# A change to a kernel

A Trainium2 kernel in Tile for eight cores. Each change is traced through the code before it is run; then its result is given, and at the end why.

## The inputs

From the reference program:

~~~python
D_MODEL = 1024
BATCH = 1
SEQ = 2048
DEPTH = 1
D_MIX = D_MODEL
HEAD_DIM = 64
ATTN_WIDTH = D_MIX // 2
ATTN_HEADS = ATTN_WIDTH // HEAD_DIM
CONV_DIM = D_MIX - ATTN_WIDTH
CONV_GROUPS = 8
CONV_K = 3
D_FF = 2816
BLOCK_Q = 128
EPS = 1e-6
N_MOD = 6
IN_SPLITS = (ATTN_WIDTH, 2 * ATTN_WIDTH, 3 * ATTN_WIDTH, 3 * ATTN_WIDTH + ATTN_HEADS,
             3 * ATTN_WIDTH + ATTN_HEADS + CONV_DIM, 3 * ATTN_WIDTH + ATTN_HEADS + 2 * CONV_DIM)
D_IN = 3 * ATTN_WIDTH + ATTN_HEADS + 3 * CONV_DIM
kernel_name = "hymba_fox_shortconv_convffn_adaln"
_drawn_inputs = setup_float32
def setup_float32(seed: int = 0) -> dict:
    key = jax.random.key(0)
    ks = jax.random.split(key, 16)
    f32 = jnp.float32
    nrm = lambda k, shape, std: jax.random.normal(k, shape, f32) * std
    return {
        "x": nrm(ks[0], (BATCH, SEQ, D_MODEL), 1.0),
        "c": nrm(ks[1], (BATCH, D_MODEL), 1.0),
        "w_ada": nrm(ks[2], (DEPTH, D_MODEL, N_MOD * D_MODEL), 0.5 * D_MODEL ** -0.5),
        "b_ada": nrm(ks[3], (DEPTH, N_MOD * D_MODEL), 0.02),
        "norm1_g": 1.0 + nrm(ks[4], (DEPTH, D_MODEL), 0.02),
        "w_in": nrm(ks[5], (DEPTH, D_MODEL, D_IN), D_MODEL ** -0.5),
        "b_forget": jax.random.uniform(ks[6], (DEPTH, ATTN_HEADS), f32, 1.0, 4.0),
        "q_norm_g": 1.0 + nrm(ks[7], (DEPTH, HEAD_DIM), 0.02),
        "k_norm_g": 1.0 + nrm(ks[8], (DEPTH, HEAD_DIM), 0.02),
        "conv_mix_w": nrm(ks[9], (DEPTH, CONV_K, CONV_DIM), CONV_K ** -0.5),
        "w_out": nrm(ks[10], (DEPTH, D_MIX, D_MODEL), D_MIX ** -0.5),
        "norm2_g": 1.0 + nrm(ks[11], (DEPTH, D_MODEL), 0.02),
        "w_up": nrm(ks[12], (DEPTH, D_MODEL, 2 * D_FF), D_MODEL ** -0.5),
        "ffn_conv_w": nrm(ks[13], (DEPTH, CONV_K, 2 * D_FF), CONV_K ** -0.5),
        "w_down": nrm(ks[14], (DEPTH, D_FF, D_MODEL), D_FF ** -0.5),
    }
def setup_float32(seed=0):
    import zlib
    import numpy as np
    out = dict(_drawn_inputs(seed))
    spreads = {}
    factors = {'norm1_g': 6.038,
     'q_norm_g': 200.0,
     'k_norm_g': 200.0,
     'norm2_g': 63.172,
     'b_forget': 57.136}
    for name, (base, spread) in spreads.items():
        noise = np.random.default_rng([zlib.crc32(name.encode()), seed]).standard_normal(out[name].shape)
        drawn = base * np.exp(spread * noise) if base else spread * noise
        out[name] = __import__('jax').numpy.asarray(drawn.astype(out[name].dtype))
    for name, factor in factors.items():
        out[name] = (out[name] * factor).astype(out[name].dtype)
    return out
def setup_inputs():
    return {k: jnp.asarray(v).astype(jnp.bfloat16) for k, v in setup_float32(0).items()}
~~~

## The kernel

This version passes the check below.

~~~python
import itertools
import numpy as np
import concourse.bass as bass
import concourse.tile as tile
from concourse import mybir
BF = mybir.dt.bfloat16
F32 = mybir.dt.float32
ACT = mybir.ActivationFunctionType
ALU = mybir.AluOpType
AX = mybir.AxisListType
GROUPS = [list(range(8))]
EPS = 1e-6
NEG = -1e30
NF = 22
NA = 4
def input_shard_spec():
    return {}
def kernel(tc, ins, outs):
    nc = tc.nc
    V, S, G, PE = nc.vector, nc.scalar, nc.gpsimd, nc.tensor
    pid = nc.partition_id()
    out = outs[0]
    x = ins["x"][0]
    w_in = ins["w_in"][0]
    w_up = ins["w_up"][0]
    w_down = ins["w_down"][0]
    w_out = ins["w_out"][0]
    S.preload_act_table_set("natural_log_exp_and_others")
    with (
        tc.sbuf_pool(name="wts", bufs=1) as wp,
        tc.sbuf_pool(name="keep", bufs=1) as kp,
        tc.psum_pool(name="ps", bufs=2) as pp,
    ):
        NB = [6, 6, 6, 4]
        RO = 73728
        R1 = RO + 16384
        wr = wp.tile([128, 8, 385], BF, name="wr", offset=RO)
        xt = [wp.tile([128, 1024], BF, name=f"xt{p}", offset=RO + 6176 + 2048 * p) for p in range(2)]
        xsend = [wp.tile([128, 4, 128], BF, name=f"xsend{p}", offset=RO + 10272 + 1024 * p) for p in range(4)]
        wada = [
            wp.tile([128, 8, 256], BF, name="wadaA", offset=R1 + 32768),
            wp.tile([128, 8, 512], BF, name="wadaB", offset=R1 + 32768 + 4096),
        ]
        XTh = [wp.tile([128, 8, 4, 128], BF, name=f"XT{p}", offset=R1 + 8192 * p) for p in range(4)]
        def XT(p, k, sl):
            return XTh[2 * p + k // 4][:, sl, k % 4, :]
        ident = kp.tile([128, 128], BF, name="ident")
        M1 = kp.tile([128, 512], F32, name="M1")
        M2 = kp.tile([128, 128], BF, name="M2")
        U = kp.tile([128, 128], F32, name="U")
        onesf = kp.tile([128, 128], F32, name="onesf")
        ones = kp.tile([128, 128], BF, name="ones")
        bones = kp.tile([128, 128], BF, name="bones")
        onesd = kp.tile([128, 128], BF, name="onesd")
        V.memset(ones[:], 1.0)
        V.memset(onesd[:], 1.0 / 1024)
        V.memset(onesf[:], 1.0)
        V.memset(bones[:], 0.0)
        V.memset(bones[0:64, 0:64], 1.0)
        V.memset(bones[64:128, 64:128], 1.0)
        G.affine_select(out=ident[:], in_=ones[:], pattern=[[-1, 128]], compare_op=ALU.is_equal, fill=0.0, base=0, channel_multiplier=1)
        V.memset(M1[:], 0.0)
        V.memset(M2[:], 0.0)
        G.affine_select(out=M2[:], in_=M2[:], pattern=[[1, 128]], compare_op=ALU.is_ge, fill=NEG, base=0, channel_multiplier=-1)
        G.affine_select(out=M1[:, 384:512], in_=M1[:, 384:512], pattern=[[-1, 128]], compare_op=ALU.is_ge, fill=NEG, base=0, channel_multiplier=1)
        G.affine_select(out=U[:], in_=onesf[:], pattern=[[1, 128]], compare_op=ALU.is_ge, fill=0.0, base=0, channel_multiplier=-1)
        mods1 = kp.tile([128, 8, 2], F32, name="mods1")
        mods2 = kp.tile([128, 8, 4], F32, name="mods2")
        m1f = mods1[:].rearrange("p r j -> p (r j)")
        m2f = mods2[:].rearrange("p r j -> p (r j)")
        xTr = [kp.tile([128, 8, 130], BF, name=f"xTr{p}") for p in range(2)]
        mixs = [kp.tile([128, 8, 130], BF, name=f"mixs{p}") for p in range(2)]
        mixr = [kp.tile([128, 8, 130], BF, name=f"mixr{p}") for p in range(2)]
        pvA = kp.tile([128, 22], F32, name="pvA")
        pvB = kp.tile([128, 14], F32, name="pvB")
        a1 = kp.tile([128, 8], F32, name="a1")
        a2 = kp.tile([128, 8], F32, name="a2")
        fcf = kp.tile([128, 3, 44], F32, name="fcf")
        epst = kp.tile([128, 1], F32, name="epst")
        V.memset(epst[:], EPS)
        with tc.sbuf_pool(name="ph1", bufs=1) as p1:
            SC = wp.tile([128, 10, 512], BF, name="SC", offset=49152)
            xh = SC[0:4, 8:10, :].rearrange("p a b -> p (a b)")
            xhat = [SC[:, 4 + 2 * p:6 + 2 * p, :].rearrange("p a b -> p (a b)") for p in range(2)]
            ws = p1.tile([128, 8, 385], BF, name="ws")
            prA = p1.tile([22, 128], BF, name="prA")
            prB = p1.tile([14, 128], BF, name="prB")
            V.memset(prB[:], 0.0)
            nc.scalar.dma_start(out=xt[1][:], in_=x[bass.ds(pid * 128 + 1024, 128), :])
            wa4 = ins["w_ada"][0].rearrange("(k p) f -> p k f", p=128)
            bada = ins["b_ada"][0]
            nc.sync.dma_start(out=xt[0][:], in_=x[bass.ds(pid * 128, 128), :])
            nc.sync.dma_start(out=wada[0][:], in_=wa4[:, :, bass.ds(pid * 256, 256)])
            nc.sync.dma_start(out=prA[0:8, :], in_=ins["c"][0].rearrange("(k p) -> k p", p=128))
            nc.sync.dma_start(out=prA[8:16, :], in_=ins["norm1_g"][0].rearrange("(k p) -> k p", p=128))
            nc.sync.dma_start(out=prA[16:18, :], in_=bada[bass.ds(pid * 256, 256)].rearrange("(j p) -> j p", p=128))
            nc.sync.dma_start(out=prA[18:22, :], in_=bada[bass.ds(pid * 512 + 2048, 512)].rearrange("(j p) -> j p", p=128))
            hmt = nc.inline_tensor(np.concatenate([np.zeros((1, 128)), np.ones((7, 128))]).astype(np.float32), name="hmt")
            hrow = p1.tile([1, 128], F32, name="hrow")
            G.dma_start(out=prB[9:10, 0:64], in_=ins["q_norm_g"][0:1, :])
            G.dma_start(out=prB[9:10, 64:128], in_=ins["k_norm_g"][0:1, :])
            G.dma_start(out=prB[8:9, 0:1], in_=ins["b_forget"][0:1, bass.ds(pid, 1)])
            G.dma_start(out=prB[10:13, 0:64], in_=ins["conv_mix_w"][0][:, bass.ds(pid * 64, 64)])
            G.dma_start(out=prB[0:8, :], in_=ins["norm2_g"][0].rearrange("(k p) -> k p", p=128))
            w3 = w_in.rearrange("(k p) f -> p k f", p=128)
            segs = [(0, 0, 64), (512, 64, 64), (2568, 128, 64), (1544, 192, 64), (1024, 256, 64), (2056, 320, 64)]
            for src, dst, n in segs[:4]:
                nc.sync.dma_start(out=wr[:, :, dst:dst + n], in_=w3[:, :, bass.ds(pid * 64 + src, n)])
            nc.sync.dma_start(out=wr[:, :, 384:385], in_=w3[:, :, bass.ds(pid + 1536, 1)])
            for src, dst, n in segs[4:]:
                nc.sync.dma_start(out=wr[:, :, dst:dst + n], in_=w3[:, :, bass.ds(pid * 64 + src, n)])
            ppa = pp.tile([128, 22], BF, name="ppa", tag="m", bufs=2)
            PE.transpose(ppa[:], prA[:], ident[0:22, 0:22])
            V.tensor_copy(pvA[:], ppa[:])
            ce = p1.tile([128, 8], F32, name="ce")
            cact = p1.tile([128, 8], BF, name="cact")
            S.activation(out=ce[:], in_=pvA[:, 0:8], func=ACT.Exp, scale=-1.0)
            V.tensor_scalar(out=ce[:], in0=ce[:], scalar1=1.0, scalar2=None, op0=ALU.add)
            V.reciprocal(ce[:], ce[:])
            V.tensor_tensor(out=cact[:], in0=ce[:], in1=pvA[:, 0:8], op=ALU.mult)
            def xprep(p):
                sqa = SC[:, 2 * p, :]
                sqb = SC[:, 2 * p + 1, :]
                ss = p1.tile([128, 2], F32, name="ss", bufs=2)
                S.activation(out=sqa, in_=xt[p][:, 0:512], func=ACT.Square, accum_out=ss[:, 0:1])
                V.tensor_tensor_reduce(
                    out=sqb, in0=xt[p][:, 512:1024], in1=xt[p][:, 512:1024], scale=1.0 / 1024, scalar=EPS,
                    op0=ALU.mult, op1=ALU.add, accum_out=ss[:, 1:2],
                )
                S.activation(out=ss[:, 0:1], in_=ss[:, 0:1], func=ACT.Ln, scale=1.0 / 1024, bias=ss[:, 1:2])
                S.activation(out=ss[:, 0:1], in_=ss[:, 0:1], func=ACT.Exp, scale=-0.5)
                for h in range(2):
                    V.tensor_scalar(out=xhat[p][:, 512 * h:512 * h + 512], in0=xt[p][:, 512 * h:512 * h + 512], scalar1=ss[:, 0:1], scalar2=None, op0=ALU.mult)
                    pt = pp.tile([128, 512], BF, name="pt", tag="s", bufs=3)
                    for k in range(4):
                        PE.transpose(pt[:, k * 128:k * 128 + 128], xhat[p][:, 512 * h + k * 128:512 * h + k * 128 + 128], ident[:])
                    xs2 = xsend[2 * p + h][:].rearrange("p k f -> p (k f)")
                    if h == 0:
                        S.activation(out=xs2, in_=pt[:], func=ACT.Copy)
                    else:
                        V.tensor_copy(xs2, pt[:])
            wub = [wp.tile([128, 8, 2, 768], BF, name=f"wub{b}", offset=24576 * b) for b in range(3)]
            wu4 = w_up.rearrange("(k p) (h f) -> p k h f", p=128, h=2)
            modl = [p1.tile([128, 2], F32, name="modl1"), p1.tile([128, 4], F32, name="modl2")]
            def ada(g, j0, n):
                pm = pp.tile([128, 512], F32, name="pm", tag="m", bufs=2)
                for j in range(n):
                    for k in range(8):
                        PE.matmul(pm[:, j:j + 1], wada[g][:, k, j * 128:j * 128 + 128], cact[:, k:k + 1], start=(k == 0), stop=(k == 7))
                V.tensor_tensor(out=modl[g][:], in0=pm[:, 0:n], in1=pvA[:, 16 + j0:16 + j0 + n], op=ALU.add)
            bias = p1.tile([128, 3], F32, name="bias")
            zb = p1.tile([128, 1], F32, name="zb")
            dg = p1.tile([64, 3, 64], BF, name="dg")
            gqf = p1.tile([128, 1], F32, name="gqf")
            sh1 = p1.tile([128, 8], BF, name="sh1")
            cc1 = tc.collective(
                replica_groups=GROUPS, shared_outs=[XTh[0][:], XTh[1][:], XTh[2][:], XTh[3][:], mods1[:], mods2[:]], sems=6
            )
            cc = cc1.__enter__()
            if True:
                def send(i, dst, src, pat):
                    return i, dst, cc.remote_dma_broadcast_einops(dst, src, remote_sem=cc.sems[i], repeat=pat)
                def land(h):
                    cc.wait_inc(cc.sems[h[0]], h[2], acquire=[h[1]])
                PX = "R p k f -> S p R k f"
                ada(0, 0, 2)
                h0 = send(0, mods1[:], modl[0][:], "R p j -> S p R j")
                xprep(0)
                h1 = send(1, XTh[0][:], xsend[0][:], PX)
                h2_ = send(2, XTh[1][:], xsend[1][:], PX)
                land(h0)
                V.scalar_tensor_tensor(out=a1[:], in0=m1f[:, 8:16], scalar=1.0, in1=pvA[:, 8:16], op0=ALU.add, op1=ALU.mult)
                V.tensor_copy(sh1[:], m1f[:, 0:8])
                for k in range(8):
                    if k % 2:
                        S.activation(out=ws[:, k], in_=wr[:, k], func=ACT.Copy, scale=a1[:, k:k + 1])
                    else:
                        V.tensor_scalar(out=ws[:, k], in0=wr[:, k], scalar1=a1[:, k:k + 1], scalar2=None, op0=ALU.mult)
                xprep(1)
                h3 = send(3, XTh[2][:], xsend[2][:], PX)
                h4 = send(4, XTh[3][:], xsend[3][:], PX)
                land(h1)
                for q in range(2):
                    G.tensor_copy(wada[1][0:1, 4 * q, 0:1], XTh[0][0:1, 0, 0, 0:1])
                    nc.sync.dma_start(out=wada[1][:, 4 * q:4 * q + 4], in_=wa4[:, 4 * q:4 * q + 4, bass.ds(pid * 512 + 2048, 512)])
                land(h2_)
                fcw = p1.tile([44, 3, 128], BF, name="fcw")
                G.tensor_copy(fcw[0:1, 0, 0:1], XTh[1][0:1, 0, 0, 0:1])
                nc.sync.dma_start(out=fcw[:], in_=ins["ffn_conv_w"][0].rearrange("t (j p) -> j t p", p=128))
                ppb = pp.tile([128, 14], BF, name="ppb", tag="m", bufs=2)
                PE.transpose(ppb[:], prB[:], ident[0:14, 0:14])
                V.tensor_copy(pvB[:, 0:13], ppb[:, 0:13])
                pb = pp.tile([128, 512], F32, name="pb", tag="m", bufs=2)
                for m in range(3):
                    for k in range(8):
                        PE.matmul(pb[:, m:m + 1], wr[:, k, m * 128:m * 128 + 128], sh1[:, k:k + 1], start=(k == 0), stop=(k == 7))
                for k in range(8):
                    PE.matmul(pb[0:1, 4:5], sh1[:, k:k + 1], wr[:, k, 384:385], start=(k == 0), stop=(k == 7))
                V.tensor_copy(bias[:], pb[:, 0:3])
                brow = p1.tile([1, 1], F32, name="brow")
                V.tensor_tensor(out=brow[:], in0=pb[0:1, 4:5], in1=pvB[0:1, 8:9], op=ALU.add)
                pb3 = pp.tile([128, 512], F32, name="pb3", tag="m", bufs=2)
                PE.matmul(pb3[:, 0:1], onesf[0:1, :], brow[:], start=True, stop=True)
                V.tensor_copy(zb[:], pb3[:, 0:1])
                for t in range(3):
                    V.tensor_scalar(out=dg[:, t], in0=ident[0:64, 0:64], scalar1=pvB[0:64, 10 + t:11 + t], scalar2=None, op0=ALU.mult)
                V.tensor_scalar(out=gqf[0:64], in0=pvB[0:64, 9:10], scalar1=0.125, scalar2=None, op0=ALU.mult)
                V.tensor_copy(gqf[64:128], pvB[64:128, 9:10])
                land(h3)
                land(h4)
                nc.sync.dma_start(out=hrow[:], in_=hmt[bass.ds(pid, 1), :])
                nc.sync.dma_start(out=xh[0:2, :], in_=x[bass.ds((pid * 128 + 2046) % 2048, 2), :])
                nc.sync.dma_start(out=xh[2:4, :], in_=x[bass.ds(pid * 128 + 1022, 2), :])
                for b in range(3):
                    for h in range(2):
                        for q in range(2):
                            G.tensor_copy(wub[b][0:1, 4 * q, h, 0:1], XTh[3][0:1, 0, 0, 0:1])
                            nc.sync.dma_start(out=wub[b][:, 4 * q:4 * q + 4, h], in_=wu4[:, 4 * q:4 * q + 4, h, 768 * b:768 * b + 768])
            def mods2_exchange():
                ada(1, 2, 4)
                land(send(5, mods2[:], modl[1][:], "R p j -> S p R j"))
                cc1.__exit__(None, None, None)
                V.scalar_tensor_tensor(out=a2[:], in0=m2f[:, 16:24], scalar=1.0, in1=pvB[:, 0:8], op0=ALU.add, op1=ALU.mult)
            def late_setup():
                phm = pp.tile([128, 512], F32, name="phm", tag="m", bufs=2)
                PE.matmul(phm[:, 0:1], hrow[:], onesf[0:1, 0:1], start=True, stop=True)
                V.tensor_copy(pvB[:, 13:14], phm[:, 0:1])
                pfc = pp.tile([128, 3, 44], BF, name="pfc", tag="m", bufs=2)
                for t in range(3):
                    PE.transpose(pfc[:, t, :], fcw[:, t, :], ident[0:44, 0:44])
                V.tensor_copy(fcf[:], pfc[:])
                for p in range(2):
                    ptr = pp.tile([128, 1024], BF, name="ptr", tag="m", bufs=2)
                    for k in range(8):
                        PE.transpose(ptr[:, k * 128:k * 128 + 128], xt[p][:, k * 128:k * 128 + 128], ident[:])
                    V.tensor_copy(xTr[p][:, :, 2:130], ptr[:].rearrange("p (k f) -> p k f", k=8))
                pth = pp.tile([128, 8, 4], BF, name="pth", tag="m", bufs=2)
                for k in range(8):
                    PE.transpose(pth[:, k, :], xh[:, k * 128:k * 128 + 128], ident[0:4, 0:4])
                for p in range(2):
                    V.tensor_copy(xTr[p][:, :, 0:2], pth[:, :, 2 * p:2 * p + 2])
                wout = wp.tile([128, 8, 1024], BF, name="wout", offset=RO)
                for half in range(2):
                    nc.sync.dma_start(
                        out=wout[64 * half:64 * half + 64],
                        in_=w_out[512 * half:512 * half + 512, :].rearrange("(r p) f -> p r f", p=64),
                    )
                return wout
            QA = p1.tile([128, 2048], BF, name="QA")
            KA = p1.tile([128, 2048], BF, name="KA")
            VB = p1.tile([128, 16, 132], BF, name="VB")
            PR = p1.tile([64, 2050], BF, name="PR")
            FG = p1.tile([128, 16], F32, name="FG")
            PF = p1.tile([128, 17], F32, name="PF")
            G.memset(QA[64:128, :], 0.0)
            G.memset(KA[64:128, :], 0.0)
            G.memset(KA[64:67, :], 1.0)
            G.memset(QA[96:99, :], 1.0)
            G.memset(VB[:, :, 64:66], 1.0)
            G.memset(PR[:, 0:2], 0.0)
            G.memset(PF[:, 0:1], 0.0)
            G.memset(mixs[0][:, 0, 0:2], 0.0)
            def split(src, n, name, terms):
                sp = p1.tile([128, n, terms], BF, name="sp" + name, bufs=4)
                V.tensor_copy(sp[:, :, 0], src)
                if terms == 2:
                    V.tensor_tensor(out=sp[:, :, 1], in0=src, in1=sp[:, :, 0], op=ALU.subtract)
                    return sp
                r = p1.tile([128, n], F32, name="r" + name, bufs=2)
                V.tensor_tensor(out=r[:], in0=src, in1=sp[:, :, 0], op=ALU.subtract)
                V.tensor_copy(sp[:, :, 1], r[:])
                V.tensor_tensor(out=sp[:, :, 2], in0=r[:], in1=sp[:, :, 1], op=ALU.subtract)
                return sp
            def rows(sp, n, terms, dst):
                pr = pp.tile([128, 512], F32, name="prow", tag="m", bufs=2)
                for t in range(n):
                    PE.matmul(pr[0:terms, t * 128:t * 128 + 128], sp[:, t, :], ident[:], start=True, stop=True)
                S.activation(out=dst, in_=pr[0:terms, 0:128 * n], func=ACT.Copy)
            def qk_mm(c, lo, hi, acc, ms=(0, 1)):
                p, s0 = c // 2, 4 * (c % 2)
                for m in ms:
                    for k in range(lo, hi):
                        PE.matmul(acc[m][:], ws[:, k, 128 * m:128 * m + 128], XT(p, k, slice(s0, s0 + 4)), start=(k == 0), stop=(k == 7))
            def qk_acc(tag, bufs):
                return [pp.tile([128, 512], F32, name=f"pq{m}", tag=tag, bufs=bufs) for m in range(2)]
            def pv_unit(c, t0):
                p, s0 = c // 2, 4 * (c % 2)
                i = 4 * c + t0
                pvg = pp.tile([128, 2, 129], F32, name="pvg", tag="a", bufs=2)
                for t in range(2):
                    for k in range(8):
                        PE.matmul(pvg[:, t, :], XT(p, k, s0 + t0 + t), ws[:, k, 256:385], start=(k == 0), stop=(k == 7))
                S.activation(
                    out=VB[:, i:i + 2, :].rearrange("p t (a b) -> p t a b", a=2)[:, :, :, 0:64],
                    in_=pvg[:, :, 0:128].rearrange("p t (a b) -> p t a b", a=2), func=ACT.Copy,
                )
                S.activation(out=FG[:, i:i + 2], in_=pvg[:, :, 128], func=ACT.Identity, bias=zb[:])
            def z_chain(c):
                z = FG[:, 4 * c:4 * c + 4]
                az = p1.tile([128, 4], F32, name="az", bufs=2)
                lf = p1.tile([128, 4], F32, name="lf", bufs=2)
                V.scalar_tensor_tensor(out=az[:], in0=z, scalar=-1.0, in1=z, op0=ALU.mult, op1=ALU.max)
                S.activation(out=az[:], in_=az[:], func=ACT.Exp, scale=-1.0)
                S.activation(out=az[:], in_=az[:], func=ACT.Ln, bias=1.0)
                V.scalar_tensor_tensor(out=lf[:], in0=z, scalar=0.0, in1=az[:], op0=ALU.min, op1=ALU.subtract)
                V.tensor_tensor_scan(out=PF[:, 4 * c + 1:4 * c + 5], data0=onesf[:, 0:4], data1=lf[:], initial=PF[:, 4 * c:4 * c + 1], op0=ALU.mult, op1=ALU.add)
                return lf
            def f_split(c, lf):
                pf = pp.tile([128, 512], F32, name="pf", tag="m", bufs=2)
                PE.matmul(pf[:, 0:4], U[:], lf[:], start=True, stop=False)
                PE.matmul(pf[:, 0:4], onesf[:], PF[:, 4 * c:4 * c + 4], start=False, stop=True)
                nfc = p1.tile([128, 4], F32, name="nfc", bufs=2)
                V.tensor_scalar(out=nfc[:], in0=pf[:, 0:4], scalar1=-1.0, scalar2=None, op0=ALU.mult)
                return split(nfc[:], 4, "f", 3)
            def f_rows(c, sp):
                rows(sp, 4, 3, KA[96:99, 512 * c:512 * c + 512])
            def qk_stat(c, pq):
                qs = p1.tile([128, 512], F32, name="qs", bufs=2)
                sq = p1.tile([128, 512], BF, name="qsq", bufs=2)
                S.activation(out=sq[:], in_=pq[:], func=ACT.Square, bias=bias[:, 0:1])
                S.activation(out=qs[:], in_=pq[:], func=ACT.Identity, bias=bias[:, 0:1])
                return qs, sq
            def qk_norm(c, qs, sq):
                cols = slice(512 * c, 512 * c + 512)
                pss = pp.tile([128, 512], F32, name="pss", tag="m", bufs=2)
                PE.matmul(pss[:], bones[:], sq[:], start=True, stop=True)
                rq = p1.tile([128, 512], F32, name="rq", bufs=2)
                S.activation(out=rq[:], in_=pss[:], func=ACT.Ln, scale=1.0 / 64, bias=epst[:])
                S.activation(out=rq[:], in_=rq[:], func=ACT.Exp, scale=-0.5)
                V.scalar_tensor_tensor(out=QA[0:64, cols], in0=qs[0:64], scalar=gqf[0:64], in1=rq[0:64], op0=ALU.mult, op1=ALU.mult)
                V.scalar_tensor_tensor(out=KA[0:64, cols], in0=qs[64:128], scalar=gqf[64:128], in1=rq[64:128], op0=ALU.mult, op1=ALU.mult)
            def cx_prod(c, pc):
                cgs = p1.tile([64, 512], BF, name="cgs", bufs=2)
                S.activation(out=cgs[:], in_=pc[0:64], func=ACT.Identity, bias=bias[0:64, 1:2])
                V.scalar_tensor_tensor(out=PR[:, 512 * c + 2:512 * c + 514], in0=pc[64:128], scalar=bias[64:128, 1:2], in1=cgs[:], op0=ALU.add, op1=ALU.mult)
            def conv_mix(c):
                p, s0 = c // 2, 4 * (c % 2)
                pbg = pp.tile([64, 512], BF, name="pbg", tag="m", bufs=2)
                for t in range(4):
                    PE.transpose(pbg[:, t * 128:t * 128 + 128], VB[:, 4 * c + t, 66:130], ident[:])
                bgs = p1.tile([64, 512], F32, name="bgs", bufs=1)
                S.activation(out=bgs[:], in_=pbg[:], func=ACT.Identity, bias=bias[64:128, 2:3])
                pt1 = pp.tile([64, 512], F32, name="pt1", tag="m", bufs=2)
                for t in range(3):
                    PE.matmul(pt1[:], dg[:, t], PR[:, 512 * c + t:512 * c + t + 512], start=(t == 0), stop=(t == 2))
                V.tensor_tensor(
                    out=mixs[p][64:128, s0:s0 + 4, 2:130],
                    in0=pt1[:].rearrange("p (t f) -> p t f", t=4),
                    in1=bgs[:].rearrange("p (t f) -> p t f", t=4),
                    op=ALU.mult,
                )
            def proj_units(c):
                pv_unit(c, 0)
                yield
                pv_unit(c, 2)
                lf = z_chain(c)
                yield
                acc = qk_acc("a", 2)
                qk_mm(c, 0, 8, acc, (0,))
                qs, sq = qk_stat(c, acc[0])
                yield
                sp = f_split(c, lf)
                qk_mm(c, 0, 8, acc, (1,))
                cx_prod(c, acc[1])
                qk_norm(c, qs, sq)
                yield
                f_rows(c, sp)
                conv_mix(c)
                yield
            PTs = {}
            def a1_(i):
                n = (i + 1) * 128
                nch = (n + 511) // 512
                mx = p1.tile([128, 4], F32, name="mx", bufs=4)
                nm = p1.tile([128, 1], F32, name="nm", bufs=4)
                scr = p1.tile([128, 512], BF, name="scr", bufs=1)
                for ch in range(nch):
                    w = min(512, n - 512 * ch)
                    last = ch == nch - 1
                    pS = pp.tile([128, 512], F32, name="pS", tag="s", bufs=3)
                    PE.matmul(pS[:, 0:w], QA[:, i * 128:i * 128 + 128], KA[:, 512 * ch:512 * ch + w], start=True, stop=True)
                    if last:
                        V.tensor_tensor_reduce(
                            out=scr[:, 0:w], in0=pS[:, 0:w], in1=M1[:, 512 - w:512], scale=1.0, scalar=3 * NEG,
                            op0=ALU.add, op1=ALU.max, accum_out=mx[:, ch:ch + 1],
                        )
                    else:
                        V.reduce_max(mx[:, ch:ch + 1], pS[:, 0:w], axis=AX.X)
                V.tensor_reduce(out=nm[:], in_=mx[:, 0:nch], axis=AX.X, op=ALU.max, negate=True)
                rows(split(nm[:], 1, "m", 2), 1, 2, QA[64:66, i * 128:i * 128 + 128])
            def a2_(i):
                PT = p1.tile([128, 16, 128], BF, name="PTt", bufs=3)
                PTs[i] = PT
                for j0 in range(0, i + 1, 4):
                    n = min(4, i + 1 - j0)
                    pT = pp.tile([128, 512], F32, name="pT", tag="s", bufs=3)
                    for jj in range(n):
                        j = j0 + jj
                        PE.matmul(pT[:, jj * 128:jj * 128 + 128], KA[:, j * 128:j * 128 + 128], QA[:, i * 128:i * 128 + 128], start=True, stop=(j < i))
                        if j == i:
                            PE.matmul(pT[:, jj * 128:jj * 128 + 128], ident[:], M2[:], start=False, stop=True)
                    S.activation(out=PT[:, j0:j0 + n, :], in_=pT[:, 0:128 * n].rearrange("p (a b) -> p a b", b=128), func=ACT.Exp)
            def a3_(i):
                p, s = i // 8, i % 8
                PT = PTs.pop(i)
                po = pp.tile([128, 65], F32, name="po", tag="o", bufs=1)
                for j in range(i + 1):
                    PE.matmul(po[:], PT[:, j], VB[:, j, 0:65], start=(j == 0), stop=(j == i))
                rc = p1.tile([128, 1], F32, name="rc", bufs=2)
                at = p1.tile([128, 64], BF, name="at", bufs=2)
                V.reciprocal(rc[:], po[:, 64:65])
                S.activation(out=at[:], in_=po[:, 0:64], func=ACT.Copy, scale=rc[:])
                pa = pp.tile([64, 128], BF, name="pa", tag="m", bufs=2)
                PE.transpose(pa[:], at[:], ident[:])
                S.activation(out=mixs[p][0:64, s, 2:130], in_=pa[:], func=ACT.Identity, bias=bias[0:64, 2:3])
                if i < 15:
                    i2 = i + 1
                    G.tensor_copy(mixs[i2 // 8][:, i2 % 8, 0:2], mixs[p][:, s, 128:130])
            def drain(gen, n):
                for _ in range(n):
                    if next(gen, "end") == "end":
                        return
            def exchange(p):
                with tc.collective(replica_groups=GROUPS, shared_outs=[mixr[p][:]], sems=1) as cc:
                    inc = cc.remote_dma_broadcast_einops(mixr[p][:], mixs[p][:], remote_sem=cc.sems[0], rearrange="R p S f -> S p R f")
                    cc.wait_inc(cc.sems[0], inc, acquire=[mixr[p][:]])
            acc0, acc1 = qk_acc("a", 2), qk_acc("s", 3)
            for h in range(2):
                qk_mm(0, 4 * h, 4 * h + 4, acc0)
                qk_mm(1, 4 * h, 4 * h + 4, acc1)
            st0 = qk_stat(0, acc0[0])
            cx_prod(0, acc0[1])
            st1 = qk_stat(1, acc1[0])
            cx_prod(1, acc1[1])
            qk_norm(0, *st0)
            qk_norm(1, *st1)
            lfs = []
            for c in range(2):
                pv_unit(c, 0)
                pv_unit(c, 2)
                lfs.append(z_chain(c))
            sps = [f_split(c, lfs[c]) for c in range(2)]
            for c in range(2):
                f_rows(c, sps[c])
            conv_mix(0)
            conv_mix(1)
            mods2_exchange()
            wd = [
                None,
                wp.tile([128, 8, 1024], BF, name="wd1", offset=R1 + 16384),
                wp.tile([128, 6, 1024], BF, name="wd2", offset=R1 + 32768),
            ]
            wd3 = w_down.rearrange("(j p) f -> p j f", p=128)
            def load_wd(b, gate):
                n = 8 if b < 2 else 6
                for h in range(2):
                    lo, hi = h * n // 2, (h + 1) * n // 2
                    nc.sync.dma_start(out=wd[b][0:1, lo, 0:1], in_=gate[0:1, 0, 0:1])
                    nc.sync.dma_start(out=wd[b][:, lo:hi], in_=wd3[:, 8 * b + lo:8 * b + hi])
            X1, H2 = [None, None], [None, None]
            GTs = [None, None]
            cnt = [0]
            p2s = []
            def etile(name, shape, dt, off):
                cnt[0] += 1
                return wp.tile(shape, dt, name=f"e{name}{cnt[0]}", offset=R1 + off)
            def mk(p, name, shape, dt, bufs, off, i=0):
                if p == 0 and (i < NA or name not in ("u0", "u1", "sg", "pr")):
                    return etile(name, shape, dt, off + (i % bufs) * ((shape[-1] * 4 + 31) // 32 * 32))
                return p2s[0].tile(shape, dt, name=name, bufs=bufs)
            def head_units(p):
                x1 = mk(p, "x1", [128, 8, 130], F32, 1, 0)
                h2 = mk(p, "h2", [128, 8, 130], BF, 1, 4160)
                GTs[p] = mk(p, "gt", [128, NF, 128], BF, 1, 6240)
                sq = mk(p, "sq2", [128, 8, 130], BF, 1, 11872)
                for m in range(8):
                    pw = pp.tile([128, 130], F32, name="pw", tag="a", bufs=2)
                    for r in range(8):
                        PE.matmul(pw[:], wout[:, r, m * 128:m * 128 + 128], mixr[p][:, r, :], start=(r == 0), stop=(r == 7))
                    V.scalar_tensor_tensor(out=x1[:, m], in0=pw[:], scalar=m2f[:, m:m + 1], in1=xTr[p][:, m], op0=ALU.mult, op1=ALU.add)
                    S.activation(out=sq[:, m], in_=x1[:, m], func=ACT.Square)
                    if m % 2:
                        yield
                pn = pp.tile([128, 130], F32, name="pn", tag="m", bufs=2)
                for m in range(8):
                    PE.matmul(pn[:], onesd[:], sq[:, m], start=(m == 0), stop=(m == 7))
                r2 = mk(p, "r2", [128, 130], F32, 1, 13952)
                S.activation(out=r2[:], in_=pn[:], func=ACT.Ln, bias=epst[:])
                S.activation(out=r2[:], in_=r2[:], func=ACT.Exp, scale=-0.5)
                for m in range(8):
                    th = mk(p, "th", [128, 130], F32, 3, 14496, m)
                    V.scalar_tensor_tensor(out=th[:], in0=x1[:, m], scalar=a2[:, m:m + 1], in1=r2[:], op0=ALU.mult, op1=ALU.mult)
                    S.activation(out=h2[:, m], in_=th[:], func=ACT.Identity, bias=m2f[:, 8 + m:9 + m])
                if p == 0:
                    V.tensor_scalar(out=h2[:, :, 0:2], in0=h2[:, :, 0:2], scalar1=pvB[:, 13:14], scalar2=None, op0=ALU.mult)
                X1[p], H2[p] = x1, h2
                yield
            def up(p, j):
                h2, gt = H2[p], GTs[p]
                us = []
                for half in range(2):
                    f = j + NF * half
                    tag = "a" if half or (p == 0 and j < NA) else "s"
                    pu = pp.tile([128, 130], F32, name="pu", tag=tag, bufs=3 if tag == "s" else 2)
                    for k in range(8):
                        PE.matmul(pu[:], wub[j // 6][:, k, half, (j % 6) * 128:(j % 6) * 128 + 128], h2[:, k, :], start=(k == 0), stop=(k == 7))
                    u = mk(p, f"u{half}", [128, 128], F32, 2 if p == 0 and j < NA else 3, 11872 + 1024 * half, j)
                    S.activation(out=u[:], in_=pu[:, 0:128], func=ACT.Copy, scale=fcf[:, 0, f:f + 1])
                    V.scalar_tensor_tensor(out=u[:], in0=pu[:, 1:129], scalar=fcf[:, 1, f:f + 1], in1=u[:], op0=ALU.mult, op1=ALU.add)
                    V.scalar_tensor_tensor(out=u[:], in0=pu[:, 2:130], scalar=fcf[:, 2, f:f + 1], in1=u[:], op0=ALU.mult, op1=ALU.add)
                    us.append(u)
                sg = mk(p, "sg", [128, 128], F32, 2, 11872 + 2048, j)
                if p == 0 and j < 13:
                    pr = mk(p, "pr", [128, 128], F32, 2, 11872 + 3072, j)
                    V.tensor_scalar(out=sg[:], in0=us[0][:], scalar1=-44.0, scalar2=None, op0=ALU.max)
                    S.activation(out=sg[:], in_=sg[:], func=ACT.Exp, scale=-1.0)
                    S.activation(out=sg[:], in_=sg[:], func=ACT.Ln, bias=1.0)
                    S.activation(out=sg[:], in_=sg[:], func=ACT.Exp, scale=-1.0)
                    G.tensor_tensor(out=pr[:], in0=us[0][:], in1=us[1][:], op=ALU.mult)
                    G.tensor_tensor(out=gt[:, j], in0=sg[:], in1=pr[:], op=ALU.mult)
                else:
                    S.activation(out=sg[:], in_=us[0][:], func=ACT.Silu)
                    G.tensor_tensor(out=gt[:, j], in0=sg[:], in1=us[1][:], op=ALU.mult)
            def fill0():
                yield from head_units(0)
                for j in range(NA):
                    up(0, j)
                    yield
            late = iter(())
            early = itertools.chain(proj_units(2), proj_units(3))
            for i in range(19):
                if i < 16:
                    a1_(i)
                if 0 <= i - 2 < 16:
                    a2_(i - 2)
                if 0 <= i - 3:
                    a3_(i - 3)
                if i < 10:
                    drain(early, 1)
                if i == 4:
                    wout = late_setup()
                if i == 10:
                    exchange(0)
                    load_wd(2, mixr[0])
                    load_wd(1, mixr[0])
                    late = fill0()
                if i >= 12:
                    drain(late, 1 if i < 16 else 2)
            exchange(1)
            drain(late, 99)
        with tc.sbuf_pool(name="ph2", bufs=1, reuse_waits="tile") as p2:
            p2s.append(p2)
            wub.append(p2.tile([128, 8, 2, 512], BF, name="wub3"))
            for h in range(2):
                nc.sync.dma_start(out=wub[3][0:1, 0, h, 0:1], in_=mixr[1][0:1, 0, 0:1])
                nc.sync.dma_start(out=wub[3][:, :, h], in_=wu4[:, :, h, 2304:2816])
            wd[0] = p2.tile([128, 8, 1024], BF, name="wd0")
            load_wd(0, mixr[1])
            for j in range(NA, 9):
                up(0, j)
            drain(head_units(1), 99)
            for p in range(2):
                for j in range(9 if p == 0 else 0, NF):
                    up(p, j)
                gt = GTs[p]
                x1 = X1[p]
                OR = wp.tile([128, 8, 1024], BF, name=f"OR{p}", offset=RO if p == 0 else 0)
                ccx = tc.collective(replica_groups=GROUPS, shared_outs=[OR[:]], sems=4 if p == 0 else 8, stream=f"o{p}")
                cc = ccx.__enter__()
                O = p2.tile([128, 1024], BF, name="O", bufs=2)
                for q in range(4):
                    hs = []
                    for m in (2 * q, 2 * q + 1):
                        py = pp.tile([128, 128], F32, name="py", tag="s", bufs=3)
                        for j in range(NF):
                            PE.matmul(py[:], wd[j // 8][:, j % 8, m * 128:m * 128 + 128], gt[:, j], start=(j == 0), stop=(j == NF - 1))
                        oT = p2.tile([128, 128], BF, name="oT", bufs=2)
                        V.scalar_tensor_tensor(out=oT[:], in0=py[:], scalar=m2f[:, 24 + m:25 + m], in1=x1[:, m, 2:130], op0=ALU.mult, op1=ALU.add)
                        pot = pp.tile([128, 128], BF, name="pot", tag="m", bufs=2)
                        PE.transpose(pot[:], oT[:], ident[:])
                        V.tensor_copy(O[:, m * 128:m * 128 + 128], pot[:])
                        if p == 1:
                            hs.append((m, 128 * m, 128))
                        elif m % 2:
                            hs.append((q, 256 * q, 256))
                        if hs and hs[-1][1] + hs[-1][2] == 128 * m + 128:
                            sl = slice(hs[-1][1], 128 * m + 128)
                            inc = cc.remote_dma_broadcast_einops(OR[:, :, sl], O[:, sl], remote_sem=cc.sems[hs[-1][0]], repeat="R p f -> S p R f")
                            hs[-1] = (hs[-1][0], sl, inc)
                    oc = OR[:, :, 256 * q:256 * q + 256]
                    for si, sl, inc in hs:
                        cc.wait_inc(cc.sems[si], inc, acquire=[OR[:, :, sl]])
                    nc.sync.dma_start(
                        out=out[0, 1024 * p:1024 * p + 1024, 256 * q:256 * q + 256].rearrange("(r t) f -> t r f", t=128),
                        in_=oc,
                    )
                ccx.__exit__(None, None, None)
~~~

## The check

Each version is built for the chip and then run in the instruction-level simulator with its race detector on. The run must end, and the outputs must be finite and agree with the reference within bounds. A version can fail by a data race, a semaphore race, a deadlock, NaN or inf, wrong values, a read of memory that it has not written, or a refusal by the build. The simulator fills memory that was never written with NaN and refuses most reads of bytes that still belong to an earlier tile. Tile gives a tile its slot at its first write; tiles of one tag take their slots in the order in which the code first writes them, while other ready work may be reordered; a deadlock over slots is found when the kernel is built.

## Change 1, to the kernel above

~~~diff
--- before.py
+++ after.py
@@ -12,7 +12,7 @@
 EPS = 1e-6
 NEG = -1e30
 NF = 22
-NA = 4
+NA = 8
 def input_shard_spec():
     return {}
 def kernel(tc, ins, outs):
@@ -86,15 +86,14 @@
             prA = p1.tile([22, 128], BF, name="prA")
             prB = p1.tile([14, 128], BF, name="prB")
             V.memset(prB[:], 0.0)
-            nc.scalar.dma_start(out=xt[1][:], in_=x[bass.ds(pid * 128 + 1024, 128), :])
             wa4 = ins["w_ada"][0].rearrange("(k p) f -> p k f", p=128)
             bada = ins["b_ada"][0]
+            nc.scalar.dma_start(out=prA[0:8, :], in_=ins["c"][0].rearrange("(k p) -> k p", p=128))
             nc.sync.dma_start(out=xt[0][:], in_=x[bass.ds(pid * 128, 128), :])
             nc.sync.dma_start(out=wada[0][:], in_=wa4[:, :, bass.ds(pid * 256, 256)])
-            nc.sync.dma_start(out=prA[0:8, :], in_=ins["c"][0].rearrange("(k p) -> k p", p=128))
-            nc.sync.dma_start(out=prA[8:16, :], in_=ins["norm1_g"][0].rearrange("(k p) -> k p", p=128))
-            nc.sync.dma_start(out=prA[16:18, :], in_=bada[bass.ds(pid * 256, 256)].rearrange("(j p) -> j p", p=128))
-            nc.sync.dma_start(out=prA[18:22, :], in_=bada[bass.ds(pid * 512 + 2048, 512)].rearrange("(j p) -> j p", p=128))
+            nc.scalar.dma_start(out=prA[8:16, :], in_=ins["norm1_g"][0].rearrange("(k p) -> k p", p=128))
+            nc.scalar.dma_start(out=prA[16:18, :], in_=bada[bass.ds(pid * 256, 256)].rearrange("(j p) -> j p", p=128))
+            nc.scalar.dma_start(out=prA[18:22, :], in_=bada[bass.ds(pid * 512 + 2048, 512)].rearrange("(j p) -> j p", p=128))
             hmt = nc.inline_tensor(np.concatenate([np.zeros((1, 128)), np.ones((7, 128))]).astype(np.float32), name="hmt")
             hrow = p1.tile([1, 128], F32, name="hrow")
             G.dma_start(out=prB[9:10, 0:64], in_=ins["q_norm_g"][0:1, :])
@@ -106,9 +105,13 @@
             segs = [(0, 0, 64), (512, 64, 64), (2568, 128, 64), (1544, 192, 64), (1024, 256, 64), (2056, 320, 64)]
             for src, dst, n in segs[:4]:
                 nc.sync.dma_start(out=wr[:, :, dst:dst + n], in_=w3[:, :, bass.ds(pid * 64 + src, n)])
-            nc.sync.dma_start(out=wr[:, :, 384:385], in_=w3[:, :, bass.ds(pid + 1536, 1)])
-            for src, dst, n in segs[4:]:
-                nc.sync.dma_start(out=wr[:, :, dst:dst + n], in_=w3[:, :, bass.ds(pid * 64 + src, n)])
+            def load_rest():
+                V.tensor_copy(xt[1][0:1, 0:1], xsend[1][0:1, 0, 0:1])
+                nc.sync.dma_start(out=xt[1][:], in_=x[bass.ds(pid * 128 + 1024, 128), :])
+                V.tensor_copy(wr[0:1, 0, 256:385:128], xsend[1][0:1, 0, 0:2])
+                for src, dst, n in segs[4:]:
+                    nc.sync.dma_start(out=wr[:, :, dst:dst + n], in_=w3[:, :, bass.ds(pid * 64 + src, n)])
+                nc.sync.dma_start(out=wr[:, :, 384:385], in_=w3[:, :, bass.ds(pid + 1536, 1)])
             ppa = pp.tile([128, 22], BF, name="ppa", tag="m", bufs=2)
             PE.transpose(ppa[:], prA[:], ident[0:22, 0:22])
             V.tensor_copy(pvA[:], ppa[:])
@@ -167,15 +170,18 @@
                 h0 = send(0, mods1[:], modl[0][:], "R p j -> S p R j")
                 xprep(0)
                 h1 = send(1, XTh[0][:], xsend[0][:], PX)
+                load_rest()
                 h2_ = send(2, XTh[1][:], xsend[1][:], PX)
                 land(h0)
                 V.scalar_tensor_tensor(out=a1[:], in0=m1f[:, 8:16], scalar=1.0, in1=pvA[:, 8:16], op0=ALU.add, op1=ALU.mult)
                 V.tensor_copy(sh1[:], m1f[:, 0:8])
-                for k in range(8):
-                    if k % 2:
-                        S.activation(out=ws[:, k], in_=wr[:, k], func=ACT.Copy, scale=a1[:, k:k + 1])
-                    else:
-                        V.tensor_scalar(out=ws[:, k], in0=wr[:, k], scalar1=a1[:, k:k + 1], scalar2=None, op0=ALU.mult)
+                def scale_w(lo, hi):
+                    for k in range(8):
+                        if k % 2:
+                            S.activation(out=ws[:, k, lo:hi], in_=wr[:, k, lo:hi], func=ACT.Copy, scale=a1[:, k:k + 1])
+                        else:
+                            V.tensor_scalar(out=ws[:, k, lo:hi], in0=wr[:, k, lo:hi], scalar1=a1[:, k:k + 1], scalar2=None, op0=ALU.mult)
+                scale_w(0, 256)
                 xprep(1)
                 h3 = send(3, XTh[2][:], xsend[2][:], PX)
                 h4 = send(4, XTh[3][:], xsend[3][:], PX)
@@ -191,19 +197,10 @@
                 PE.transpose(ppb[:], prB[:], ident[0:14, 0:14])
                 V.tensor_copy(pvB[:, 0:13], ppb[:, 0:13])
                 pb = pp.tile([128, 512], F32, name="pb", tag="m", bufs=2)
-                for m in range(3):
+                for m in range(2):
                     for k in range(8):
                         PE.matmul(pb[:, m:m + 1], wr[:, k, m * 128:m * 128 + 128], sh1[:, k:k + 1], start=(k == 0), stop=(k == 7))
-                for k in range(8):
-                    PE.matmul(pb[0:1, 4:5], sh1[:, k:k + 1], wr[:, k, 384:385], start=(k == 0), stop=(k == 7))
-                V.tensor_copy(bias[:], pb[:, 0:3])
-                brow = p1.tile([1, 1], F32, name="brow")
-                V.tensor_tensor(out=brow[:], in0=pb[0:1, 4:5], in1=pvB[0:1, 8:9], op=ALU.add)
-                pb3 = pp.tile([128, 512], F32, name="pb3", tag="m", bufs=2)
-                PE.matmul(pb3[:, 0:1], onesf[0:1, :], brow[:], start=True, stop=True)
-                V.tensor_copy(zb[:], pb3[:, 0:1])
-                for t in range(3):
-                    V.tensor_scalar(out=dg[:, t], in0=ident[0:64, 0:64], scalar1=pvB[0:64, 10 + t:11 + t], scalar2=None, op0=ALU.mult)
+                V.tensor_copy(bias[:, 0:2], pb[:, 0:2])
                 V.tensor_scalar(out=gqf[0:64], in0=pvB[0:64, 9:10], scalar1=0.125, scalar2=None, op0=ALU.mult)
                 V.tensor_copy(gqf[64:128], pvB[64:128, 9:10])
                 land(h3)
@@ -221,6 +218,21 @@
                 land(send(5, mods2[:], modl[1][:], "R p j -> S p R j"))
                 cc1.__exit__(None, None, None)
                 V.scalar_tensor_tensor(out=a2[:], in0=m2f[:, 16:24], scalar=1.0, in1=pvB[:, 0:8], op0=ALU.add, op1=ALU.mult)
+            def vb_setup():
+                scale_w(256, 385)
+                pbv = pp.tile([128, 512], F32, name="pbv", tag="m", bufs=2)
+                for k in range(8):
+                    PE.matmul(pbv[:, 0:1], wr[:, k, 256:384], sh1[:, k:k + 1], start=(k == 0), stop=(k == 7))
+                for k in range(8):
+                    PE.matmul(pbv[0:1, 4:5], sh1[:, k:k + 1], wr[:, k, 384:385], start=(k == 0), stop=(k == 7))
+                V.tensor_copy(bias[:, 2:3], pbv[:, 0:1])
+                brow = p1.tile([1, 1], F32, name="brow")
+                V.tensor_tensor(out=brow[:], in0=pbv[0:1, 4:5], in1=pvB[0:1, 8:9], op=ALU.add)
+                pb3 = pp.tile([128, 512], F32, name="pb3", tag="m", bufs=2)
+                PE.matmul(pb3[:, 0:1], onesf[0:1, :], brow[:], start=True, stop=True)
+                V.tensor_copy(zb[:], pb3[:, 0:1])
+                for t in range(3):
+                    V.tensor_scalar(out=dg[:, t], in0=ident[0:64, 0:64], scalar1=pvB[0:64, 10 + t:11 + t], scalar2=None, op0=ALU.mult)
             def late_setup():
                 phm = pp.tile([128, 512], F32, name="phm", tag="m", bufs=2)
                 PE.matmul(phm[:, 0:1], hrow[:], onesf[0:1, 0:1], start=True, stop=True)
@@ -428,6 +440,7 @@
             for h in range(2):
                 qk_mm(0, 4 * h, 4 * h + 4, acc0)
                 qk_mm(1, 4 * h, 4 * h + 4, acc1)
+            vb_setup()
             st0 = qk_stat(0, acc0[0])
             cx_prod(0, acc0[1])
             st1 = qk_stat(1, acc1[0])
@@ -465,7 +478,7 @@
                 cnt[0] += 1
                 return wp.tile(shape, dt, name=f"e{name}{cnt[0]}", offset=R1 + off)
             def mk(p, name, shape, dt, bufs, off, i=0):
-                if p == 0 and (i < NA or name not in ("u0", "u1", "sg", "pr")):
+                if p == 0 and (i < NA or name not in ("u0", "u1", "v", "sg", "pr")):
                     return etile(name, shape, dt, off + (i % bufs) * ((shape[-1] * 4 + 31) // 32 * 32))
                 return p2s[0].tile(shape, dt, name=name, bufs=bufs)
             def head_units(p):
@@ -488,7 +501,7 @@
                 S.activation(out=r2[:], in_=pn[:], func=ACT.Ln, bias=epst[:])
                 S.activation(out=r2[:], in_=r2[:], func=ACT.Exp, scale=-0.5)
                 for m in range(8):
-                    th = mk(p, "th", [128, 130], F32, 3, 14496, m)
+                    th = mk(p, "th", [128, 130], F32, 3 if p == 0 else 2, 14496, m)
                     V.scalar_tensor_tensor(out=th[:], in0=x1[:, m], scalar=a2[:, m:m + 1], in1=r2[:], op0=ALU.mult, op1=ALU.mult)
                     S.activation(out=h2[:, m], in_=th[:], func=ACT.Identity, bias=m2f[:, 8 + m:9 + m])
                 if p == 0:
@@ -500,17 +513,24 @@
                 us = []
                 for half in range(2):
                     f = j + NF * half
-                    tag = "a" if half or (p == 0 and j < NA) else "s"
+                    tag = "a" if half or (p == 0 and j < 5) else "s"
                     pu = pp.tile([128, 130], F32, name="pu", tag=tag, bufs=3 if tag == "s" else 2)
                     for k in range(8):
                         PE.matmul(pu[:], wub[j // 6][:, k, half, (j % 6) * 128:(j % 6) * 128 + 128], h2[:, k, :], start=(k == 0), stop=(k == 7))
+                    pre = p == 0 and j < 10
                     u = mk(p, f"u{half}", [128, 128], F32, 2 if p == 0 and j < NA else 3, 11872 + 1024 * half, j)
                     S.activation(out=u[:], in_=pu[:, 0:128], func=ACT.Copy, scale=fcf[:, 0, f:f + 1])
-                    V.scalar_tensor_tensor(out=u[:], in0=pu[:, 1:129], scalar=fcf[:, 1, f:f + 1], in1=u[:], op0=ALU.mult, op1=ALU.add)
-                    V.scalar_tensor_tensor(out=u[:], in0=pu[:, 2:130], scalar=fcf[:, 2, f:f + 1], in1=u[:], op0=ALU.mult, op1=ALU.add)
+                    if half == 0 and not pre:
+                        v = mk(p, "v", [128, 128], F32, 3, 0, j)
+                        S.activation(out=v[:], in_=pu[:, 1:129], func=ACT.Copy, scale=fcf[:, 1, f:f + 1])
+                        V.scalar_tensor_tensor(out=u[:], in0=pu[:, 2:130], scalar=fcf[:, 2, f:f + 1], in1=u[:], op0=ALU.mult, op1=ALU.add)
+                        G.tensor_tensor(out=u[:], in0=u[:], in1=v[:], op=ALU.add)
+                    else:
+                        V.scalar_tensor_tensor(out=u[:], in0=pu[:, 1:129], scalar=fcf[:, 1, f:f + 1], in1=u[:], op0=ALU.mult, op1=ALU.add)
+                        V.scalar_tensor_tensor(out=u[:], in0=pu[:, 2:130], scalar=fcf[:, 2, f:f + 1], in1=u[:], op0=ALU.mult, op1=ALU.add)
                     us.append(u)
                 sg = mk(p, "sg", [128, 128], F32, 2, 11872 + 2048, j)
-                if p == 0 and j < 13:
+                if p == 0 and j < 10:
                     pr = mk(p, "pr", [128, 128], F32, 2, 11872 + 3072, j)
                     V.tensor_scalar(out=sg[:], in0=us[0][:], scalar1=-44.0, scalar2=None, op0=ALU.max)
                     S.activation(out=sg[:], in_=sg[:], func=ACT.Exp, scale=-1.0)
~~~

### Trace

1. Hunks in the diff's order.
   - `NA` goes from 4 to 8 (the `etile` slots).
   - The `prA` loads move to the scalar queue, and the early `xt[1]` load goes.
   - `load_rest` holds the `xt[1]` load and `wr` columns 256..384, behind two Vector copies.
   - `scale_w(0, 256)` replaces the full-width scaling.
   - `pb` keeps m = 0, 1. `vb_setup` takes the rest (tag "m": `pbv`, `pb3`) and is called after the first `qk_mm` calls.
   - `mk` knows "v", and `th` has 2 bufs for p = 1.
   - `up`: the tag threshold becomes 5, `v` is added, and the exp path is kept for p = 0, j < 10.

2. `prA`: rows 0:8, 8:16, 16:18 and 18:22 are all still written, 22 rows in total. `PE.transpose(ppa[:], prA[:], ...)` follows in the code, so Tile orders it behind the four loads whichever queue issues them.

3. `load_rest`: is each source written first? `xsend[1]` is written by `xprep(0)` at h = 1 through `V.tensor_copy(xs2, pt[:])`, and `xprep(0)` precedes the call. `256:385:128` names elements 256 and 384, shape [1,2]; the source `xsend[1][0:1, 0, 0:2]` is also [1,2]. Both are bf16 in SBUF and start at partition 0. The DMA into 256:320 and the one into 384:385 overlap the gate elements as write after write, which Tile tracks. Segment 320:384 is not held by the gate, but it only writes bytes nobody has read, so its timing does not matter.

4. `xt[1]` readers: `xprep(1)` and `late_setup` come after `load_rest`. The bytes are RO+8224 to RO+10272; `xsend[0]` starts at RO+10272 and `wr` ends at RO+6160. No overlap. The send of `xsend[1]` and the gate copies are both reads.

5. Does anything read `wr` or `ws` columns from 256 up before they exist? `scale_w(0, 256)` reads 0:256, `pb` uses m*128 up to 256, and `qk_mm` reads `ws` at 128*m with m at most 1. The first `ws[:, k, 256:385]` reader is `pv_unit`, called after `vb_setup`, which starts with `scale_w(256, 385)`. `wout`, which overlays `wr`, is first written in `late_setup` at i == 4, after the last `wr` read. Each name is therefore in order.

6. `bias[:, 2:3]`, `zb` and `dg`: their readers are `conv_mix`, `a3_` and `pv_unit`. All run after `vb_setup`. `qk_stat` and `cx_prod` read columns 0 and 1, written by `V.tensor_copy(bias[:, 0:2], pb[:, 0:2])`. `brow` needs `pvB[0:1, 8:9]`, copied from `ppb` earlier.

7. `pbv` holds two groups in one bank. The first ends (k = 7) before the second's `start`. The Trainium skill's page on PSUM says that the first matmul's flag clears bits, not data, so column 0 stays readable. Could tag "m" deadlock? `pb` is freed by its `bias` copy; `pbv` is read by `bias` and `brow`; `pb3` needs only `brow`. `acc0` holds both "a" slots and `acc1` two of the three "s" slots, but `vb_setup` uses neither tag. No cycle.

8. Collective: `load_rest` sits between sends and waits only on local data. Semaphores 0..5 keep one send and one `land` each, and `cc1.__exit__` still follows `land(send(5, ...))`.

9. `fill0` with `NA` = 8. `head_units(0)` gives 5 units, and `up` gives 8. Drains: i = 12..15 take 4; i = 16 takes the last head unit and j = 0; i = 17 takes j = 1, 2; i = 18 takes j = 3, 4. The remaining j = 5, 6, 7 run after `exchange(1)`. So the tag "s" use from j = 5 starts after the last `pT`, which matches the threshold 5. Weights are `wub[0]` for j < 6 and `wub[1]` for 6, 7, both in the first load loop.

10. `etile` bytes for j < 8: u0 11872..12896, u1 12896..13920, sg 13920..14944, pr 14944..15968, below `wd1` at 16384. They overlay `sq2`, `r2` and `th`, whose last reads come earlier in `head_units(0)`. j and j+2 share a slot; j = 2 waits for j = 0's readers, which depend on nothing later. j = 8 and 9 take pool tiles; `range(NA, 9)` is now j = 8 only, and the second loop still starts at 9, so 0..21 are each done once.

11. `v` exists for half 0 when p = 1 or j >= 10. For p = 0 the name is in the exclusion list and j >= 8, so it comes from `p2s[0]`, not offset 0 of R1 where `x1` lives. ScalarE reads PSUM into `v`; Vector adds the third tap with one PSUM input; GpSimd adds `u` and `v`, both SBUF. The sum is w0, w1 and w2 taps as before. Silu now begins at j = 10, the same function.

12. Space in ph2, in bytes per partition.
   - `wp` ends at R1 + 45056 = 135168.
   - `kp`: constants 4352, mods 192, `xTr`/`mixs`/`mixr` 12480, `pvA` 96, `pvB` 64, `a1`/`a2` 64, `fcf` 544, `epst` 32: 17824. Base 152992.
   - ph2: wub3 16384, wd0 16384, O 4096, oT 512, u0 and u1 3072, sg 1024, pr 1024, v 1536, x1 4160, h2 2080, gt 5632, sq2 2080, r2 544, th 2*544 = 1088: 59616.
   - Total 212608, against about 212800. It fits by about 200 bytes; three `th` slots would have exceeded it. The Trainium skill's SBUF page gives the usable size as about 208 KiB, so this margin is real but thin.

13. `th` with 2 bufs at p = 1: V writes tile m, ScalarE reads it into `h2`, and m + 2 then reuses the slot. No later `th` is needed to free an earlier one. `v` with 3 bufs is freed by its GpSimd add, equally self-contained.

14. Weighing: no data, semaphore or slot fault follows from the printed lines. The riskiest new access is the late read of `wr`/`ws` columns 256..384, closed by `vb_setup()` standing before every `pv_unit` and `conv_mix`. The residual risk is the SBUF total, about 200 bytes under the limit, where a small unseen allocation would make the build refuse. The forecast is that the version passes.

Verdict before the run: it passes the check (chance of passing: 82 in 100).

### Result

The version passed the check.

## Why change 1 passed

A near version deadlocked:

~~~text
concourse.bass_interp.DeadlockException: Deadlock detected!
Tile ev46_2346 (needed by I-2347, InstActivation from kernel.py::525) is waiting for a slot of tag 'offset=90112 bytes=512 bufs=1 align_bytes=32' of pool 'wts' (bufs=1); live tiles on the bytes of that tag's free slots: ex11_1402.
Tile pu_2428 (needed by I-2429, InstMatmult from kernel.py::519) is waiting for a slot of tag 's' of pool 'ps' (bufs=3); all of that tag's slots are held by pu_2335, pu_2366, pu_2397.
[cut]
~~~

From that version to this one:

~~~diff
--- before.py
+++ after.py
@@ -522,5 +522,5 @@
                     S.activation(out=u[:], in_=pu[:, 0:128], func=ACT.Copy, scale=fcf[:, 0, f:f + 1])
                     if half == 0 and not pre:
-                        v = mk(p, "v", [128, 128], F32, 3, 0)
+                        v = mk(p, "v", [128, 128], F32, 3, 0, j)
                         S.activation(out=v[:], in_=pu[:, 1:129], func=ACT.Copy, scale=fcf[:, 1, f:f + 1])
                         V.scalar_tensor_tensor(out=u[:], in0=pu[:, 2:130], scalar=fcf[:, 2, f:f + 1], in1=u[:], op0=ALU.mult, op1=ALU.add)
~~~

The easiest place to break was the new `v` tile, first asked for at p = 0, j = 10. In `v = mk(p, "v", [128, 128], F32, 3, 0, j)` the argument `j` makes `i < NA` false (10 against 8), and "v" stands in the tuple of names, so `mk` returns a `p2s[0]` tile with 3 slots.

The near version omits `j`. Then i = 0 < 8, and `etile` puts `v` at R1 + 0 = 73728 + 16384 = 90112, the offset in the message. The 45 earlier `etile` calls (13 in `head_units(0)`, 4 for each of 8 j) make this `v` number 46, as in `ev46_2346`. The live tile `ex11_1402` is x1 of p = 0.

That x1 is still to be read by `in1=x1[:, m, 2:130]`, after `py`, which needs every `gt[:, j]`. `gt[:, 10]` needs `u`, and `u` needs `v`. So `v` waits for bytes that are freed only by a reader that itself waits for `v`. The three held `pu` tiles are likely half 0 of j = 10, 11 and 12, each unread by its `v` activation.

The deciding rule, shown by the message, is that a tile gets its bytes only once no live tile holds them.

On a chip. No chip run of this version is shown, and a pass in the simulator leaves that open.

The trace in hindsight. Step 11 decided it: `v` comes "from `p2s[0]`, not offset 0 of R1 where `x1` lives", which is exactly what the near version lost by omitting the argument `j`. Step 12 recounts to 135168 + 17824 + 59616 = 212608, about 200 bytes under about 212800, and a third `th` slot would exceed that. The pass settles that the build found space, the one doubt left open in step 14, and that tags "m", "a" and "s" do not lock.

To carry over. When a change adds a tile through a helper that picks fixed bytes or a rotating pool from an index with a default, evaluate the helper's branch with the real arguments, and check that the tile living on those bytes does not need the new one before its last read.
